# A change to a kernel

A Trainium2 kernel in Tile. Each change is traced through the code before it is run; then its result is given, and at the end why.

## The inputs

From the reference program:

~~~python
D_MODEL = 1024
BATCH = 1
SEQ = 256
DEPTH = 2
N_HEADS = 16
HEAD_DIM = 64
ATTN_DIM = N_HEADS * HEAD_DIM
ROT_DIM = HEAD_DIM // 4
ROPE_THETA = 500000.0
D_FF = 2816
FFN_RESIDUAL_WEIGHT = 0.5
N_A_LAYERS = DEPTH // 2
N_B_LAYERS = DEPTH - N_A_LAYERS
DILATION_PAIRS = ((128, 1), (512, 4), (2048, 16))
MOBA_BLOCK = 256
MOBA_TOPK = 3
MOBA_Q_CHUNK = 32
RMS_EPS = 1e-6
kernel_name = 'hybrid_dilated_moba_yoco'
_drawn_inputs = setup_inputs
def setup_inputs(seed: int = 0) -> dict:
    key = jax.random.key(seed)
    ks = jax.random.split(key, 18)
    f32 = jnp.float32
    def w(k, shape, fan_in):
        return jax.random.normal(k, shape, f32) * (fan_in ** -0.5)
    def gain(k, shape):
        return 1.0 + 0.02 * jax.random.normal(k, shape, f32)
    return {
        'x': jax.random.normal(ks[0], (BATCH, SEQ, D_MODEL), f32),
        'ffn1_norm': gain(ks[1], (DEPTH, D_MODEL)),
        'ffn1_w_gate': w(ks[2], (DEPTH, D_MODEL, D_FF), D_MODEL),
        'ffn1_w_up': w(ks[3], (DEPTH, D_MODEL, D_FF), D_MODEL),
        'ffn1_w_down': w(ks[4], (DEPTH, D_FF, D_MODEL), D_FF),
        'mix_norm': gain(ks[5], (DEPTH, D_MODEL)),
        'ffn2_norm': gain(ks[6], (DEPTH, D_MODEL)),
        'ffn2_w_gate': w(ks[7], (DEPTH, D_MODEL, D_FF), D_MODEL),
        'ffn2_w_up': w(ks[8], (DEPTH, D_MODEL, D_FF), D_MODEL),
        'ffn2_w_down': w(ks[9], (DEPTH, D_FF, D_MODEL), D_FF),
        'a_w_qkv': w(ks[10], (N_A_LAYERS, D_MODEL, 3 * ATTN_DIM), D_MODEL),
        'a_w_o': w(ks[11], (N_A_LAYERS, ATTN_DIM, D_MODEL), ATTN_DIM),
        'kv_norm': gain(ks[12], (D_MODEL,)),
        'kv_w': w(ks[13], (D_MODEL, 2 * ATTN_DIM), D_MODEL),
        'b_w_q': w(ks[14], (N_B_LAYERS, D_MODEL, ATTN_DIM), D_MODEL),
        'b_w_o': w(ks[15], (N_B_LAYERS, ATTN_DIM, D_MODEL), ATTN_DIM),
        'final_norm': gain(ks[16], (D_MODEL,)),
    }
def setup_inputs(seed=0):
    import zlib
    import numpy as np
    out = dict(_drawn_inputs(seed))
    spreads = {}
    factors = {'ffn1_norm': 4.464,
     'mix_norm': 6.527,
     'ffn2_norm': 5.076,
     'kv_norm': 8.0,
     'final_norm': 2.859}
    for name, (base, spread) in spreads.items():
        noise = np.random.default_rng([zlib.crc32(name.encode()), seed]).standard_normal(out[name].shape)
        drawn = base * np.exp(spread * noise) if base else spread * noise
        out[name] = __import__('jax').numpy.asarray(drawn.astype(out[name].dtype))
    for name, factor in factors.items():
        out[name] = (out[name] * factor).astype(out[name].dtype)
    return out
~~~

## The kernel

This version passes the check below.

~~~python
from contextlib import ExitStack
import numpy as np
import concourse.bass as bass
import concourse.tile as tile
from concourse import mybir
from concourse.masks import make_identity
from concourse._compat import with_exitstack
F32 = mybir.dt.float32
F32R = mybir.dt.float32r
AF = mybir.ActivationFunctionType
ALU = mybir.AluOpType
P = 128
S = 256
NT = S // P
D = 1024
KD = D // P
F = 2816
KF = F // P
H = 16
DH = 64
HG = 4
NG = H // HG
ROT = 16
HALF = ROT // 2
LEAD = 4
SEVEN = {f: {i: i + 1 for i in range(8)} for f in ("f20", "f21")}
SEVEN["f10"] = {0: 1, 1: 2, 2: 4, 4: 6, 5: 8, 7: 9}
SEVEN["f11"] = {0: 1, 1: 2, 3: 4, 4: 5, 5: 8, 6: 9, 7: 10}
EARLY = {"f10": {8 + 2 * i: 1 + i for i in range(4)}, "f20": {12: 6, 16: 7}, "f11": {6 + 2 * i: 1 + i for i in range(6)}, "f21": {12: 6, 16: 7}}
SPARE = {f: "x" if f == "f11" else "kx" for f in SEVEN}
EPS = 1e-6
SCALE = DH ** -0.5
BIG = 1e30
GAINS = [("ffn1_norm", 0), ("mix_norm", 0), ("ffn2_norm", 0), ("kv_norm", None),
         ("ffn1_norm", 1), ("mix_norm", 1), ("ffn2_norm", 1)]
def shape_constants():
    inv = np.float32(500000.0) ** (-np.arange(HALF, dtype=np.float32) / np.float32(HALF))
    ang = np.arange(S, dtype=np.float32)[:, None] * inv.astype(np.float32)[None, :]
    cos, sin = np.cos(ang).astype(np.float32), np.sin(ang).astype(np.float32)
    rot = np.zeros((NT, P, 2, ROT), np.float32)
    for t in range(NT):
        c, s = cos[t * P:(t + 1) * P], sin[t * P:(t + 1) * P]
        rot[t, :, 0] = np.concatenate([c, c], axis=1)
        rot[t, :, 1] = np.concatenate([-s, s], axis=1)
    diff = np.arange(S)[:, None] - np.arange(S)[None, :]
    causal = diff >= 0
    count = np.zeros((S, S), np.float32)
    for window, dil in ((128, 1), (512, 4), (2048, 16)):
        count += causal & (diff <= window) & (diff % dil == 0)
    masks = np.zeros((2, P, 3 * P), np.float32)
    for i, c in enumerate((count, causal.astype(np.float32))):
        with np.errstate(divide="ignore"):
            m = np.where(c > 0, np.log(np.maximum(c, 1)) / SCALE, -BIG).astype(np.float32)
        masks[i, :, :P] = m[:P, :P]
        masks[i, :, P:] = m[P:]
    return rot, masks
@with_exitstack
def trunk(ctx: ExitStack, tc: tile.TileContext, a: dict, out: bass.AP):
    nc = tc.nc
    PS = bass.MemoryType.PSUM
    const = ctx.enter_context(tc.tile_pool(name="const", bufs=1))
    rawp = ctx.enter_context(tc.tile_pool(name="rawp", bufs=4))
    wp = ctx.enter_context(tc.tile_pool(name="wp", bufs=8))
    xp = ctx.enter_context(tc.tile_pool(name="xp", bufs=1))
    ap_ = ctx.enter_context(tc.tile_pool(name="ap", bufs=22))
    ep = ctx.enter_context(tc.tile_pool(name="ep", bufs=5))
    pp = ctx.enter_context(tc.tile_pool(name="pp", bufs=2))
    sp = ctx.enter_context(tc.tile_pool(name="sp", bufs=4))
    accp = ctx.enter_context(tc.tile_pool(name="accp", bufs=5, space=PS))
    trp = ctx.enter_context(tc.tile_pool(name="trp", bufs=3, space=PS))
    dram = ctx.enter_context(tc.tile_pool(name="dram", bufs=1, space=bass.MemoryType.DRAM))
    def atile(shape, dt=F32, name="a"):
        return ap_.tile(shape, dt, tag="a", name=name)
    def acc(name):
        return accp.tile([P, 512], F32, tag="acc", name=name)
    def flat(ap):
        return ap.rearrange("p c n -> p (c n)")
    def parts_of(hi, lo, src, scale=1.0, later=None):
        def rest():
            if isinstance(scale, float):
                return nc.vector.tensor_sub(lo, src, hi.bitcast(F32))
            return nc.vector.scalar_tensor_tensor(lo, src, scale, hi.bitcast(F32), op0=ALU.mult, op1=ALU.subtract)
        first = nc.scalar.activation(hi, src, AF.Copy, scale=scale)
        (later or (lambda call: call()))(rest)
        return first
    def etile(name):
        return ep.tile([P, NT, S], F32, tag="e", name=name)
    def trt(name):
        return trp.tile([P, 512], F32, tag="tr", name=name)
    h = const.tile([P, NT, D], F32, name="h")
    gT = const.tile([P, len(GAINS) * KD], F32, name="gT")
    nc.scalar.dma_start(gT, a["gains"])
    BF16 = mybir.dt.bfloat16
    fill = atile([P, 512], BF16, name="fill")
    nc.vector.memset(fill, 1.0)
    busy = trt("busy")
    for i in range(8):
        nc.tensor.matmul(busy, fill[:, :P], fill, start=True, stop=True)
    ones = const.tile([P, P], F32, name="ones")
    nc.vector.memset(ones, 1.0)
    expo = const.tile([P, 1], F32, name="expo")
    nc.vector.memset(expo, -0.5)
    def table(func, after):
        scrap = sp.tile([P, 1], F32, tag="scrap", name="scrap")
        nc.scalar.activation(scrap, after, func, scale=0.0)
    table(AF.Silu, expo)
    ident = const.tile([P, P], F32, name="ident")
    make_identity(nc, ident)
    rot = const.tile([P, NT, 2, ROT], F32, name="rot")
    masks = const.tile([P, 2, 3 * P], F32, tag="late", name="masks")
    def late_constants():
        nc.sync.dma_start(rot, a["rot"].rearrange("t p c n -> p t c n"))
        nc.sync.dma_start(masks, a["masks"].rearrange("i p n -> p i n"))
    FREE = ((None, None), (None, None))
    def behind(ins, other):
        tc.add_manual_dep(ins.ins, other.ins.name, mybir.DependencyInfo(mybir.DependencyClass.NoSync, mybir.DependencyReason.DATA))
    def unit(name, k, n, srcs, later=FREE):
        raw = rawp.tile([P, k, n], F32, tag="raw", name=f"raw_{name}")
        for dst, src in srcs:
            loaded[:] = [nc.sync.dma_start(raw if dst is None else raw[:, :, dst], src)]
        return pieces_of(name, raw, k, n, later)
    def pieces_of(name, raw, k, n, later=FREE):
        pieces = []
        for j in range(0, k, 1024 // n):
            kk = min(1024 // n, k - j)
            wh = wp.tile([P, kk, n], F32R, tag="wh", name=f"wh_{name}_{j}")
            wl = wp.tile([P, kk, n], F32R, tag="wl", name=f"wl_{name}_{j}")
            r = raw[:, j:j + kk, :]
            parts = [nc.scalar.activation(wh, r, AF.Copy), nc.vector.tensor_sub(wl, r, wh.bitcast(F32))]
            firsts[:] = firsts[-1:] + parts[:1]
            for ins, other in zip(parts, later[bool(j)]):
                if other is not None:
                    behind(ins, other)
            for i in range(kk):
                pieces.append((wh[:, i, :], wl[:, i, :]))
        return pieces
    def rows(w, k0, k, c0, n):
        return w[k0 * P:(k0 + k) * P, c0:c0 + n].rearrange("(k p) n -> p k n", p=P)
    def product(accs, xh, xl, ws, first, last):
        for ac, (wh, wl) in zip(accs, ws):
            nc.tensor.matmul(ac, xh, wh, start=first(ac) if callable(first) else first, stop=False)
        for ac, (wh, wl) in zip(accs, ws):
            nc.tensor.matmul(ac, xh, wl, start=False, stop=False)
        for ac, (wh, wl) in zip(accs, ws):
            nc.tensor.matmul(ac, xl, wh, start=False, stop=last)
    def products_t(acs, wss, xs, first, last):
        for ac, ws in zip(acs, wss):
            for i, ((wh, wl), x) in enumerate(zip(ws, xs)):
                nc.tensor.matmul(ac, wh, flat(x), start=first and i == 0, stop=False)
        for ac, ws in zip(acs, wss):
            for i, ((wh, wl), x) in enumerate(zip(ws, xs)):
                nc.tensor.matmul(ac[:, :S], wl, x[:, 0, :], start=False, stop=last and i == len(ws) - 1)
    pairs, turned, firsts, loaded, powers = {}, [], [], [], []
    def gain(k, gi, name, src, tag="x"):
        if k % 2 == 0:
            pairs[tag] = xp.tile([P, 2, 2, S], F32R, tag=f"{tag}{k // 2}", name=f"x_{name}_{k}")
        x = pairs[tag][:, k % 2]
        g = gT[:, gi * KD + k:gi * KD + k + 1]
        rest = []
        turned[:] = [parts_of(x[:, 0, :], x[:, 1, :], src, g, rest.append), rest[0]()]
        return x
    class Rows:
        def __init__(self, xs):
            self.xs = xs
        def __getitem__(self, t):
            return [tuple(x[:, i, t * P:(t + 1) * P] for i in range(2)) for x in self.xs]
    class Norm:
        def __init__(self, gi, name, also=None):
            self.gi, self.name, self.also = gi, name, also
            self.x, self.x2, self.col, self.row, self.late, self.turns = [], [], None, None, [], []
        def scale(self, k, src):
            self.x.append(gain(k, self.gi, self.name, src))
        def queue(self, ins):
            if self.turns:
                behind(ins, self.turns[-1][1])
        def finish(self):
            v = sp.tile([P, NT], F32, tag="var", name=f"v_{self.name}")
            nc.vector.scalar_tensor_tensor(v, self.sums[:, :, 0], EPS, self.sums[:, :, 1], op0=ALU.add, op1=ALU.add)
            r = sp.tile([P, NT], F32, tag="rms", name=f"c_{self.name}")
            powers[:] = [nc.gpsimd.tensor_tensor(r, v, expo.to_broadcast([P, NT]), op=ALU.pow)]
            half = sp.tile([P, NT], F32, tag="half", name=f"half_{self.name}")
            self.queue(nc.vector.tensor_scalar_mul(half, r, 0.5))
            less = sp.tile([P, NT], F32, tag="less", name=f"less_{self.name}")
            self.queue(nc.vector.tensor_scalar_mul(less, r, -0.5))
            self.less = [less[:, t:t + 1] for t in range(NT)]
            self.col = [r[:, t:t + 1] for t in range(NT)]
            self.half = [half[:, t:t + 1] for t in range(NT)]
        def spread(self, bank=trt):
            ps = bank(f"row_{self.name}")[:, :S]
            for t in range(NT):
                if not t:
                    diag = etile(f"diag_{self.name}")[:, :, :P]
                self.queue(nc.vector.tensor_scalar_mul(diag[:, t], ident, self.col[t]))
                nc.tensor.matmul(ps[:, t * P:(t + 1) * P], ones, diag[:, t], start=True, stop=True)
            self.row = sp.tile([P, S], F32, tag="row", name=f"r_{self.name}", bufs=1)
            nc.vector.tensor_copy(self.row, ps)
        def part(self, t, c):
            if not c and not t:
                self.sums = sp.tile([P, NT, 2], F32, tag="sums", name=f"sums_{self.name}")
            junk = atile([P, 512], name=f"sq_{self.name}_{t}{c}")
            nc.scalar.activation(junk, h[:, t, c * 512:(c + 1) * 512], AF.Square, scale=D ** -0.5,
                                 accum_out=self.sums[:, t, c:c + 1])
        def turn(self, c):
            trs = []
            for j in range(2):
                tr = trt(f"x_{self.name}_{c}{j}")
                for i in range(2):
                    k = 4 * c + 2 * j + i
                    for t in range(NT):
                        nc.tensor.transpose(tr[:, (2 * i + t) * P:(2 * i + t + 1) * P], h[:, t, k * P:(k + 1) * P], ident)
                    src = tr[:, i * S:(i + 1) * S]
                    self.scale(k, src)
                    if self.also is not None:
                        self.x2.append(gain(k, self.also, f"{self.name}2", src, "kx"))
                self.turns.append(list(turned))
        def last(self):
            if self.late is not None:
                self.turn(1)
                self.late = None
                self.finish()
        def done(self, t, c):
            self.part(t, c)
            if (t, c) == (0, 1):
                self.turn(0)
    class Agenda:
        def __init__(self):
            self.now, self.calls = 0.0, []
            self.hot, self.behind = (), {}
        def mark(self, ins):
            self.behind[ins.ins.engine] = ins.ins.name
            return ins
        def queue(self, ins):
            name = self.behind.get(ins.ins.engine)
            if name is not None:
                tc.add_manual_dep(ins.ins, name, mybir.DependencyInfo(mybir.DependencyClass.NoSync, mybir.DependencyReason.DATA))
        def clear(self, ahead=1.4):
            for at, call, _ in self.calls:
                if call in self.hot and at <= self.now + ahead:
                    return at - self.now + 0.01
            return 0.0
        def after(self, wait, call, *args):
            self.calls.append((self.now + wait, call, args))
            self.calls.sort(key=lambda c: c[0])
        def soon(self, call):
            self.after(0.7, call)
        def freed(self, rest):
            self.after(0.7, lambda: self.mark(rest()))
        def run_next(self):
            at, call, args = self.calls.pop(0)
            self.now = max(self.now, at)
            call(*args)
        def run(self, steps):
            for cost in steps:
                if cost is None:
                    self.run_next()
                    continue
                self.now += cost
                while self.calls and self.calls[0][0] <= self.now:
                    self.run_next()
    class Pieces:
        def __init__(self, specs, agenda):
            self.specs, self.raws, self.parts, self.rest = specs, [], [], []
            self.agenda, self.asked = agenda, 0
        def load(self, u):
            while len(self.raws) <= min(u, len(self.specs) - 1):
                name, k, n, srcs = self.specs[len(self.raws)]
                raw = rawp.tile([P, k, n], F32, tag="raw", name=f"raw_{name}")
                for dst, src in srcs:
                    ins = nc.sync.dma_start(raw if dst is None else raw[:, :, dst], src)
                if len(self.raws) > 2:
                    copy_behind(ins)
                self.raws.append(raw)
        def split(self, i):
            end = 2 * len(self.specs)
            while self.asked <= min(i, end - 1):
                m = self.asked
                self.load(m // 2 + 2)
                self.asked += 1
                self.agenda.after(self.agenda.clear(), self.emit, m)
        def emit(self, i):
            end = 2 * len(self.specs)
            while len(self.parts) <= i:
                m = len(self.parts)
                u, j = divmod(m, 2)
                self.load(u + 2)
                name, k, n, _ = self.specs[u]
                k //= 2
                raw = self.raws[u][:, j * k:j * k + k]
                wh, wl = [wp.tile([P, k, n], F32R, tag=tag, name=f"{tag}_{name}_{j}") for tag in ("wh", "wl")]
                self.agenda.queue(nc.scalar.activation(wh, raw, AF.Copy))
                self.parts.append([(wh[:, r, :], wl[:, r, :]) for r in range(k)])
                self.rest.append(lambda wl=wl, raw=raw, wh=wh: self.agenda.queue(nc.vector.tensor_sub(wl, raw, wh.bitcast(F32))))
                while len(self.rest) > (m < end - 1):
                    self.rest.pop(0)()
        def __getitem__(self, i):
            self.split(i + LEAD)
            end = 2 * len(self.specs)
            self.emit(min(i + 1, end - 1))
            return self.parts[i]
    TURNED = [(0, 0, 0, 512), (1, 0, 0, 512), (0, 1, 0, 512), (1, 1, 0, 512)]
    STRAIGHT = [(0, 0, 0, 512), (0, 1, 0, 512), (1, 0, 0, 512), (1, 1, 0, 512)]
    def split(name, src, n):
        wh, wl = [wp.tile([P, n], F32R, tag=tag, name=f"{tag}_{name}") for tag in ("wh", "wl")]
        nc.scalar.activation(wh, src, AF.Copy)
        def rest():
            nc.vector.tensor_sub(wl, src, wh.bitcast(F32))
        return [(wh[:, i:i + 512], wl[:, i:i + 512]) for i in range(0, n, 512)], rest
    def weight_sums(raw):
        both = [raw[:, i, :].rearrange("p (c n) -> p c n", n=512) for i in range(2)]
        (t1, _), (t4, t2) = [(b[:, 0], b[:, 1]) for b in both]
        nc.vector.tensor_add(both[0], raw[:, :, 512:], raw[:, 0, :].rearrange("p (c n) -> p c n", n=512))
        nc.vector.tensor_add(t2, raw[:, 1, 512:], t1)
        nc.vector.tensor_add(t4, raw[:, 1, :512], t2)
    class Scratch:
        def __init__(self, name, w, us):
            self.w, self.us = w, us
            self.q = dram.tile([4, len(us), P, 512], F32, tag=f"q_{name}", name=f"q_{name}")
        def copy(self, i, other):
            for r in range(2):
                k = 2 * self.us[i] + r
                behind(nc.sync.dma_start(self.q[2 * r:2 * r + 2, i].rearrange("c p n -> p c n"), self.w[k * P:(k + 1) * P, :].rearrange("p (c n) -> p c n", n=512)),
                       other)
        def add(self, n):
            to, by = ((0, 1), (1, 3), (3, 0), (2, 3))[n]
            to, by = [self.q[i].rearrange("i (a b) n -> (i a) (b n)", b=4) for i in (to, by)]
            return nc.gpsimd.dma_start(to, by, accum_op=ALU.add, max_dma_last_dim=2048)
        def kept(self, i):
            return lambda r: self.q[2 * r:2 * r + 2, i].rearrange("c p n -> p c n")
    ready_of, copies, adds = {}, [], {}
    def scratch(name, w, us, ats):
        x = Scratch(f"{name}_{us[0]}", w, us)
        for i in range(len(us)):
            copies.append((x, i))
            ready_of.setdefault(name, {})[len(ready_of.get(name, {}))] = x.kept(i)
        for n, at in enumerate(ats):
            adds.setdefault(at, []).append((x, n))
    def copy_behind(other):
        if copies:
            x, i = copies.pop(0)
            x.copy(i, other)
    def add_at(at, other=None):
        for x, n in adds.pop(at, ()):
            ins = x.add(n)
            if other is not None:
                behind(ins, other)
    def pair_of_rows(name, w, u, needed=False):
        raw = rawp.tile([P, 2, D], F32, tag="raw", name=f"raw_{name}_{u}")
        if needed:
            nc.sync.dma_start(raw[:, 0, :512], w[2 * u * P:(2 * u + 1) * P, :512])
            nc.sync.dma_start(raw[:, 1, :], w[(2 * u + 1) * P:(2 * u + 2) * P, :])
        else:
            nc.sync.dma_start(raw, rows(w, 2 * u, 2, 0, D))
        return raw
    def sevenths(name, w, u, kept=None, home=None):
        raw = pair_of_rows(name, w, u, kept is not None)
        (b11,), one = split(f"{name}_{u}_a", raw[:, 0, :512], 512)
        one()
        (b21, b22), two = split(f"{name}_{u}_b", raw[:, 1, :], 1024)
        two()
        if kept is None:
            weight_sums(raw)
            both = [raw[:, i, :] for i in range(2)]
        elif home is None:
            raw = rawp.tile([P, 2, D], F32, tag="raw", name=f"raw_{name}_{u}_t")
            both = [raw[:, i, :] for i in range(2)]
        else:
            both = [xp.tile([P, D], F32, tag=f"x{home + i}", name=f"t_{name}_{u}_{i}") for i in range(2)]
        if kept is not None:
            for i in range(2):
                nc.sync.dma_start(both[i].rearrange("p (c n) -> p c n", n=512), kept(i))
        (w1, w3), three = split(f"{name}_{u}_c", both[0], 1024)
        three()
        (w4, w2), four = split(f"{name}_{u}_d", both[1], 1024)
        four()
        return b11, b21, b22, w1, w3, w2, w4
    def down(name, w, blocks, sums, scale, less, segs, done, tail=4, halved=False, ready={}, inside={}):
        seven = SEVEN[name[:3]]
        order = [u for u in range(KF // 2) if u not in seven.values()]
        order = [seven[i] if i in seven else order.pop(0) for i in range(KF // 2)]
        accs = {(t, c): acc(f"dn_{name}_{t}_{c}") for t, c, _, _ in segs}
        p1, p5, p7 = [trt(f"dn_{name}_p{i}") for i in (1, 5, 7)]
        p6 = acc(f"dn_{name}_p6")
        held, begun = [], []
        def begins(ac):
            new = all(ac is not b for b in begun)
            begun.append(ac)
            return new
        def lhs(k, t):
            return [blocks[k][:, i, t * P:(t + 1) * P] for i in range(2)]
        def cols(ws, c, o=0, n=512):
            return tuple(w[:, c * 512 + o:c * 512 + o + n] for w in ws)
        def close(t, c, ac, o=0, by=scale):
            hc = h[:, t, c * 512 + o:c * 512 + o + ac.shape[1]]
            nc.vector.scalar_tensor_tensor(hc, ac, by[t], hc, op0=ALU.mult, op1=ALU.add)
        def gather():
            close(0, 0, p1)
            u, v = [atile([P, 512], name=f"u_{name}_{i}") for i in range(2)]
            nc.scalar.activation(u, p1, AF.Copy)
            nc.vector.tensor_sub(u, p6, u)
            close(0, 1, u)
            close(0, 1, p5)
            nc.vector.tensor_add(v, p7, u)
            close(1, 0, v, by=less)
            close(1, 1, v)
            close(1, 1, p5)
        for i, u in enumerate(order):
            if i in inside:
                inside[i]()
            if i in seven:
                j = list(seven).index(i)
                b11, b21, b22, w1, w3, w2, w4 = sevenths(name, w, u, ready.get(j), None if j < 2 or SPARE[name[:3]] == "x" else 2 * (j % 2))
                a11, a12, a22 = lhs(2 * u, 0), lhs(2 * u + 1, 0), lhs(2 * u + 1, 1)
                s1, s2, s3, s4 = [[sums[j][:, i, n] for i in range(2)] for n in range(4)]
                last = j == len(seven) - 1
                for ac, x, b, mine in ((p1, a11, b11, True), (accs[0, 0], a12, b21, False), (accs[0, 1], s4, b22, False),
                                       (p5, s1, w1, True), (p7, s3, w3, True), (p6, s2, w2, True), (accs[1, 0], a22, w4, False)):
                    product([ac], *x, [b], begins, last and mine)
                if last:
                    gather()
                continue
            for n, ws in enumerate(unit(f"{name}_{u}", 2, D, [(None, rows(w, 2 * u, 2, 0, D))])):
                k = 2 * i + n
                if k < KF - tail:
                    for t in range(NT):
                        ends = halved and t == 1 and k == 2 * max(set(range((KF - tail) // 2)) - set(seven)) + 1
                        for cs in ([0], [1]) if ends else ([0, 1],):
                            product([accs[t, c] for c in cs], *lhs(2 * u + n, t), [cols(ws, c) for c in cs], begins, ends and cs == [1])
                else:
                    held.append((2 * u + n, ws, k == KF - tail, k == KF - 1))
        if halved:
            close(1, 1, accs[1, 1])
        for t, c, _, _ in segs:
            split_ = halved and (t, c) == (1, 1)
            for o, n in ((0, 256), (256, 256)) if split_ else ((0, 512),):
                ac = trt(f"dn_{name}_{t}_{c}_{o}")[:, :n] if split_ else accs[t, c]
                for k, ws, head, end in held:
                    product([ac], *lhs(k, t), [cols(ws, c, o, n)], split_ and head, end)
                close(t, c, ac, o)
                done(t, c, o, n)
    def joined(s, ac):
        first = nc.scalar.activation(s, ac[:, S:], AF.Copy)
        nc.vector.tensor_add(s, ac[:, :S], s)
        return first
    def ffn_blocks(name, wg, wu, wd, norm, opening=False):
        blocks, ready = [], ready_of.get(name, {})
        seven = SEVEN[name]
        pairs = list(seven.values())
        most = 4 if SPARE[name] == "x" else 8
        def both(f, pair):
            acs = [acc(f"{name}_{n}{f}") for n in "gu"]
            cols = slice(f % 2 * P, (f % 2 + 1) * P)
            products_t(acs, [[(wh[:, cols], wl[:, cols]) for wh, wl in w] for w in pair], norm.x, True, True)
            return acs
        def join(f, gate, up):
            if f % 2 == 0:
                joins[:] = [etile(f"j_{name}_{n}{f}") for n in "gu"]
            begun = [joined(s[:, f % 2], ac) for s, ac in zip(joins, (gate, up))]
            if f % 2:
                close(f // 2, *joins)
            return begun
        def close(p, g, u):
            nc.vector.tensor_mul(g, g, norm.row.rearrange("p (o s) -> p o s", o=1).to_broadcast([P, 2, S]))
            ins = nc.scalar.activation(g, g, AF.Silu)
            if units:
                behind(ins, firsts[-2])
            nc.vector.tensor_mul(g, g, u)
            for i in range(2):
                x = atile([P, 2, S], F32R, name=f"act_{name}_{2 * p + i}")
                parts_of(x[:, 0], x[:, 1], g[:, i])
                blocks.append(x)
            gs.append(g)
            if p in pairs[:most]:
                add_up(p, g)
        def add_up(u, g):
            s = pp.tile([P, 4, P], F32, tag="pT", name=f"s_{name}_{u}")
            a11, a21, a12, a22 = [g[:, i, t * P:(t + 1) * P] for i in range(2) for t in range(NT)]
            nc.vector.tensor_sub(s[:, 0], a21, a22)
            nc.vector.tensor_sub(s[:, 1], a11, s[:, 0])
            nc.vector.tensor_sub(s[:, 2], a21, a11)
            nc.vector.tensor_sub(s[:, 3], a12, s[:, 1])
            if len(sums) < 4:
                x = ap_.tile([P, 2, 4, P], F32R, tag=f"qk{'hl'[len(sums) % 2]}", name=f"sums_{name}_{u}", bufs=2)
            else:
                x = xp.tile([P, 2, 4, P], F32R, tag=f"{SPARE[name]}{len(sums) - 4}", name=f"sums_{name}_{u}")
            parts_of(x[:, 0], x[:, 1], s)
            sums.append(x)
        done, gs, sums, fresh, joins, units = [], [], [], [], [], []
        def close_all():
            if done and norm.row is None:
                norm.spread()
            for args in done:
                join(*args)
            done.clear()
        def open_four():
            fs = range(4)
            acs = [[(trt if i > 2 or (i == 2 and n == "u") else acc)(f"{name}_{n}{i}") for n in "gu"] for i in fs]
            xT = [xp.tile([P, 2, S], F32, tag=f"kx{i}", name=f"xT_{i}") for i in range(4)]
            raws = [[rawp.tile([P, 4, 512], F32, tag="raw", name=f"raw_{n}{i}") for n in "gu"] for i in range(2)]
            steps = [(0, 1), (1, 1), (2, 2), (4, 2), (6, 2)]
            for k, kk in steps:
                for queue, dst, src in ((nc.sync, xT[k // 2][:, k % 2:k % 2 + kk], a["xT"][:, k:k + kk, :]),
                                        (nc.sync, raws[k // 4][0][:, k % 4:k % 4 + kk], rows(wg, k, kk, 0, 512)),
                                        (nc.sync, raws[k // 4][1][:, k % 4:k % 4 + kk],
                                         rows(wu, k, kk, 0, 512))):
                    queue.dma_start(dst, src)
            nc.sync.dma_start(h, a["x"].rearrange("(t p) d -> p t d", p=P))
            ws = {}
            def wide(k, i, b):
                nc.tensor.matmul(acs[i][b], ws[k][b][0][:, i * P:(i + 1) * P], flat(norm.x[k]), start=k == 0, stop=False)
            def narrow(k, i, b):
                nc.tensor.matmul(acs[i][b][:, :S], ws[k][b][1][:, i * P:(i + 1) * P], norm.x[k][:, 0, :],
                                 start=False, stop=k == KD - 1)
            for k, kk in steps:
                ks = range(k, k + kk)
                for i in ks:
                    norm.scale(i, xT[i // 2][:, i % 2, :])
                if k % 2 == 0:
                    tiles = [[wp.tile([P, 2, 512], F32R, tag=tag, name=f"{tag}_{n}0_{k}") for tag in ("wh", "wl")] for n in "gu"]
                for (wh, wl), raw in zip(tiles, raws[k // 4]):
                    part, raw = slice(k % 2, k % 2 + kk), raw[:, k % 4:k % 4 + kk]
                    nc.scalar.activation(wh[:, part], raw, AF.Copy)
                    nc.vector.tensor_sub(wl[:, part], raw, wh[:, part].bitcast(F32))
                for i in ks:
                    ws[i] = [(wh[:, i % 2], wl[:, i % 2]) for wh, wl in tiles]
                if k + kk < KD:
                    for i in ks:
                        for call in (wide, narrow):
                            for b in range(2):
                                for f in fs:
                                    call(i, f, b)
            for c in range(2):
                for t in range(NT):
                    norm.part(t, c)
            norm.late = None
            norm.finish()
            for f in fs:
                for call in (wide, narrow):
                    for i in ks:
                        for b in range(2):
                            call(i, f, b)
                if f == 1:
                    norm.spread(acc)
                    units.append([unit(f"{name}_{n}4", KD, S, [(None, rows(w, 0, KD, 4 * P, S))]) for n, w in (("g", wg), ("u", wu))])
                for ins in join(f, *acs[f]):
                    if f == 3:
                        behind(ins, firsts[-2])
        if opening:
            open_four()
        for f in range(4 if opening else 0, KF, 2):
            later = [FREE] * 2
            if f == 2 and name in ("f20", "f21"):
                later = [((None, None), (norm.turns[1][0], norm.turns[2][1])), ((None, None), norm.turns[3])]
            elif f == 2 and name == "f11":
                later = [(norm.turns[3], norm.turns[3])] * 2
            ws = zip(*(units.pop() if units else
                       [unit(f"{name}_{n}{f}", KD, S, [(None, rows(w, 0, KD, f * P, S))], turn)
                        for n, w, turn in (("g", wg, later[0]), ("u", wu, later[1]))]))
            if f == 0:
                acs = [[(trt if i and n == "u" else acc)(f"{name}_{n}{i}") for n in "gu"] for i in range(2)]
                for k, pair in enumerate(ws):
                    if k == 1:
                        norm.last()
                    for i in range(2):
                        for ac, (wh, wl) in zip(acs[i], pair):
                            cols = slice(i * P, (i + 1) * P)
                            products_t([ac], [[(wh[:, cols], wl[:, cols])]], norm.x[k:k + 1], k == 0, k == KD - 1)
                if norm.col is None:
                    norm.finish()
                done += [(i, *acs[i]) for i in range(2)]
                continue
            pair = list(zip(*ws))
            if name == "f20" and f > 2:
                copy_behind(loaded[0])
            if f == 4:
                add_at(name, powers[0])
            for raw, kept in fresh:
                nc.sync.dma_start(kept, raw)
            fresh.clear()
            if f in EARLY[name]:
                j = EARLY[name][f]
                u = pairs[j]
                raw = pair_of_rows(f"{name}_s", wd, u)
                weight_sums(raw)
                sums_ = dram.tile([P, 2, D], F32, tag=f"t_{name}_{u}", name=f"t_{name}_{u}")
                ready[j] = lambda i, x=sums_: x[:, i, :].rearrange("p (c n) -> p c n", n=512)
                fresh.append((raw, sums_))
            for i in (f, f + 1):
                acs = both(i, pair)
                close_all()
                done.append((i, *acs))
        close_all()
        inside = {1 + i + i // 2: lambda u=u: add_up(u, gs[u]) for i, u in enumerate(pairs[most:])}
        return blocks, sums, ready, inside
    def ffn(name, layer, which, norm, after, opening=False):
        wg, wu, wd = (a[f"ffn{which}_w_{n}"][layer] for n in ("gate", "up", "down"))
        blocks, sums, ready, inside = ffn_blocks(name, wg, wu, wd, norm, opening)
        if which == 1:
            table(AF.Exp, blocks[-1][:, 0, 0:1].bitcast(F32))
        down(f"{name}_d", wd, blocks, sums, norm.half, norm.less, TURNED, lambda t, c, o, n: after.done(t, c),
             ready=ready, inside=inside)
    def out_x(name, pieces, base, blocks, norm, tail=3):
        accs = [acc(f"ot_{name}_{t}{c}") for t, c, _, _ in TURNED]
        def step(i, k, ws):
            t, c, _, _ = TURNED[i]
            product([accs[i]], *[blocks[k][:, j, t * P:(t + 1) * P] for j in range(2)],
                    [tuple(w[:, c * 512:(c + 1) * 512] for w in ws)], k == 0, k == KD - 1)
        for k in range(KD - tail):
            ws = pieces[base + k][0]
            while len(blocks) <= k:
                yield None
            for i in range(4):
                step(i, k, ws)
                yield 0.68
        held = [(k, pieces[base + k][0]) for k in range(KD - tail, KD)]
        while len(blocks) < KD:
            yield None
        for i, (t, c, _, _) in enumerate(TURNED):
            for k, ws in held:
                step(i, k, ws)
            hc = h[:, t, c * 512:(c + 1) * 512]
            nc.vector.tensor_add(hc, accs[i], hc)
            norm.done(t, c)
    def rotate(v, t, name):
        n = v.shape[1]
        cs = rot[:, t, 0:1, :].to_broadcast([P, n, ROT])
        sn = rot[:, t, 1:2, :].to_broadcast([P, n, ROT])
        ta = sp.tile([P, n, ROT], F32, tag="rota", name=f"ra_{name}", bufs=2)
        tb = sp.tile([P, n, ROT], F32, tag="rotb", name=f"rb_{name}", bufs=2)
        nc.vector.tensor_mul(ta, v[:, :, :ROT], cs)
        nc.vector.tensor_mul(tb[:, :, :HALF], v[:, :, HALF:ROT], sn[:, :, :HALF])
        nc.vector.tensor_mul(tb[:, :, HALF:], v[:, :, :HALF], sn[:, :, HALF:])
        nc.vector.tensor_add(v[:, :, :ROT], ta, tb)
    def attention(agenda, operands, mask, name, blocks, late):
        segs = [slice(t * P, t * P + (t + 1) * P) for t in range(NT)]
        owns = [slice(i * DH, (i + 1) * DH) for i in range(2)]
        sms, pTs, outs, heads = {}, {}, {}, []
        def scores(p):
            g, b = divmod(p, HG // 2)
            (hi, lo), _ = operands(g)
            ps = [trt(f"s_{name}{p}_{i}") for i in range(2)]
            for t, seg in enumerate(segs):
                for n, (q, k) in enumerate(((hi, hi), (hi, lo), (lo, hi))):
                    for i, own in enumerate(owns):
                        nc.tensor.matmul(ps[i][:, seg], q[own, b, t, :],
                                         k[own, 2 + b].rearrange("p t n -> p (t n)")[:, :(t + 1) * P],
                                         start=n == 0, stop=n == 2)
            nm = sp.tile([P, 2, NT], F32, tag="nm", name=f"nm_{name}{p}")
            ls = sp.tile([P, 2, NT], F32, tag="ls", name=f"ls_{name}{p}")
            for i in range(2):
                sm = sms[p, i] = atile([P, 3 * P], name=f"sm_{name}{p}_{i}")
                for t, seg in enumerate(segs):
                    agenda.mark(nc.vector.tensor_tensor_reduce(sm[:, seg], ps[i][:, seg], mask[:, seg], scale=-SCALE, scalar=3e38,
                                                               op0=ALU.add, op1=ALU.min, accum_out=nm[:, i, t:t + 1]))
                agenda.after(0.7 + 0.7 * i + late * (p == H // 2 - 1), soften, sm, nm[:, i], ls[:, i], late and p == H // 2 - 1)
        def soften(sm, nm, ls, queue):
            for t, seg in enumerate(segs):
                ins = nc.scalar.activation(sm[:, seg], sm[:, seg], AF.Exp, bias=nm[:, t:t + 1], scale=-1.0,
                                           accum_out=ls[:, t:t + 1])
                if queue:
                    agenda.queue(ins)
            agenda.after(1.3, scale, sm, ls)
        def scale(sm, ls):
            nc.vector.reciprocal(ls, ls)
            for t, seg in enumerate(segs):
                ins = nc.gpsimd.tensor_scalar(sm[:, seg], sm[:, seg], ls[:, t:t + 1], None, op0=ALU.mult)
            heads.append(ins)
            add_at(len(heads), ins)
            if len(heads) == H:
                for at in sorted(at for at in adds if isinstance(at, int)):
                    add_at(at, ins)
        def turn(p, i):
            tr = trt(f"pt_{name}{p}_{i}")[:, :3 * P]
            for n in range(3):
                nc.tensor.transpose(tr[:, n * P:(n + 1) * P], sms[p, i][:, n * P:(n + 1) * P], ident)
            pT = pTs[p, i] = pp.tile([P, 2, 3 * P], F32R, tag="pT", name=f"pT_{name}{p}_{i}")
            agenda.mark(parts_of(pT[:, 0], pT[:, 1], tr, later=agenda.freed))
        def values(p, own_heads=range(2)):
            g, b = divmod(p, HG // 2)
            vs = operands(g)[1]
            if own_heads[0] == 0:
                outs[p] = etile(f"o_{name}{p}")[:, 0]
            s = outs[p]
            for i in own_heads:
                pT = pTs[p, i]
                po = (acc if i == own_heads[0] else trt)(f"po_{name}{p}_{i}").rearrange("p (n s) -> p n s", n=2)
                v0, v1 = [flat(v[:, 2 * b + i]) for v in vs]
                nc.tensor.matmul(po, v0, pT[:, :, :S], start=True, stop=False)
                nc.tensor.matmul(po[:, :, P:], v1, pT[:, :, S:], start=False, stop=True)
                nc.scalar.activation(s[owns[i]], po[DH:, 0], AF.Copy)
                agenda.soon(lambda i=i, po=po: close(p, i, s, po))
        def close(p, i, s, po):
            for n in range(2):
                nc.vector.tensor_add(s[owns[i]], po[:DH, n], s[owns[i]])
            if i == 1:
                x = atile([P, 2, S], F32R, name=f"oT_{name}{p}")
                agenda.after(1.4, lambda: parts_of(x[:, 0], x[:, 1], s, later=lambda rest: agenda.soon(lambda: arrived(x, rest))))
        def arrived(x, rest):
            rest()
            blocks.append(x)
            if len(blocks) == KD:
                table(AF.Silu, x[:, 0, 0:1].bitcast(F32))
        return scores, turn, values
    def mixer(name, segs, plan, wo, mask, after, late=0.0):
        n = HG * DH
        blocks, heads, qks, vss = [], {}, {}, {}
        specs = []
        for i, (norm, x, parts) in enumerate(segs):
            ends = [0]
            for part in parts:
                ends.append(ends[-1] + part[3])
            for k0 in range(0, KD, 4):
                specs.append((f"{''.join(part[0] for part in parts)}{name}{i}_{k0}", 4, ends[-1],
                              [(slice(at, at + c), rows(w, k0, 4, c0, c)) for at, (_, w, c0, c, _) in zip(ends, parts)]))
        base = 2 * len(specs)
        specs += [(f"{name}o_{u}", 2, D, [(None, rows(wo, 2 * u, 2, 0, D))]) for u in range(KD // 2)]
        agenda = Agenda()
        pieces = Pieces(specs, agenda)
        scores, turn, values = attention(agenda, lambda g: (qks[g], vss.get(g)), mask, name, blocks, late)
        def turns(p):
            for i in range(2):
                turn(p, i)
        agenda.hot = (scores, turns)
        def turn_in(g, t):
            if t == 0:
                qks[g] = [ap_.tile([P, 4, NT, P], F32R, tag=f"qk{i}", name=f"qk{i}_{name}{g}", bufs=2) for i in "hl"]
            tr = trt(f"qt_{name}{g}_{t}")
            for i, kind in enumerate("qk"):
                s = heads[kind, g, t].rearrange("p a b -> p (a b)")
                for k in range(2):
                    at = (2 * i + k) * P
                    nc.tensor.transpose(tr[:, at:at + P], s[:, k * P:(k + 1) * P], ident)
            agenda.mark(parts_of(*[x[:, :, t, :] for x in qks[g]], tr.rearrange("p (k n) -> p k n", n=P), later=agenda.freed))
            if t == NT - 1:
                for wait, step, p in plan[g]:
                    if step == "v" and p < 4:
                        for i in range(2):
                            agenda.after(wait + 1.5 * i, values, p, [i])
                    else:
                        agenda.after(wait, {"s": scores, "t": turns, "v": values}[step], p)
        def evacuate(i, t, r, ac, parts):
            at, turned = 0, []
            wide = sum(c for kind, _, _, c, _ in parts if kind != "v")
            if wide:
                rt = atile([P, wide // DH, DH], name=f"rt_{name}{i}_{t}")
                nc.scalar.activation(flat(rt), ac[:, :wide], AF.Copy, scale=r)
                agenda.soon(lambda: rotate(rt, t, f"{name}{i}_{t}"))
            for kind, _, _, c, first in parts:
                for j in range(c // n):
                    src = ac[:, at:at + n]
                    if kind == "v":
                        v = atile([P, HG, 2, DH], F32R, name=f"vs_{name}{first + j}_{t}")
                        vss.setdefault(first + j, []).append(v)
                        parts_of(v[:, :, 0], v[:, :, 1], src.rearrange("p (j d) -> p j d", d=DH), r, later=agenda.soon)
                    else:
                        heads[kind, first + j, t] = rt[:, at // DH:at // DH + HG]
                        turned.append(first + j)
                    at += n
            for g in sorted(set(turned)):
                if ("q", g, t) in heads and ("k", g, t) in heads:
                    agenda.after(3.2, turn_in, g, t)
        def projections():
            for i, (norm, x, parts) in enumerate(segs):
                acs = [acc(f"{''.join(part[0] for part in parts)}_{name}{i}_{t}") for t in range(NT)]
                for k0 in range(0, KD, 4):
                    for t in range(NT):
                        if i == 0 and k0 == 0 and t == 1:
                            for seg in segs:
                                seg[0].last()
                        for k in range(k0, k0 + 4):
                            w = pieces[4 * i + k // 2][k % 2]
                            product([acs[t]], *x[t][k], [w], k == 0, k == KD - 1)
                            yield 0.68
                        if k0 + 4 == KD:
                            if norm.col is None:
                                norm.finish()
                            evacuate(i, t, norm.col[t], acs[t], parts)
        agenda.run(projections())
        agenda.run(out_x(f"{name}o", pieces, base, blocks, after))
    n0, n1, n2 = Norm(0, "n0"), Norm(1, "n1"), Norm(2, "n2")
    n3, n5, n6 = Norm(4, "n3", 3), Norm(5, "n5"), Norm(6, "n6")
    ffn("f10", 0, 1, n0, n1, opening=True)
    late_constants()
    xs = Rows(n1.x)
    w, n = a["a_w_qkv"][0], HG * DH
    qk = [(n1, xs, [("q", w, g * n, n, g), ("k", w, H * DH + g * n, n, g)]) for g in range(NG)]
    v = [(n1, xs, [("v", w, 2 * H * DH + g * n, 2 * n, g)]) for g in (0, 2)]
    def steps(g):
        return [(3.0, "s", 2 * g), (8.0, "s", 2 * g + 1), (11.0, "t", 2 * g), (13.8, "v", 2 * g),
                (16.5, "t", 2 * g + 1), (19.3, "v", 2 * g + 1)]
    def ending(at):
        return [(at + 2.8 * i + wait, step, 4 + i) for i in range(4) for wait, step in ((0.0, "t"), (2.4, "v"))]
    def scratches(name, w, *ats):
        us = list(SEVEN[name].values())
        for i, at in enumerate(ats):
            scratch(name, w, us[3 * i:3 * i + 3], at)
    scratches("f20", a["ffn2_w_down"][0], (4, 6, 8, 10), (12, 14, 16, 17))
    mixer("a", [qk[0], v[0], qk[1], qk[2], qk[3], v[1]],
          [steps(0), steps(1), [(2.5, "s", 4), (7.0, "s", 5)], [(2.2, "s", 6), (5.7, "s", 7)] + ending(7.4)],
          a["a_w_o"][0], masks[:, 0, :], n2, late=1.6)
    ffn("f20", 0, 2, n2, n3)
    ffn("f11", 1, 1, n3, n5)
    xkv, xq = Rows(n3.x2), Rows(n5.x)
    wq, wkv = a["b_w_q"][0], a["kv_w"]
    kv = [(n3, xkv, [("k", wkv, g * n, n, g), ("v", wkv, H * DH + g * n, n, g)]) for g in range(2)]
    q = [(n5, xq, [("q", wq, g * n, 2 * n, g)]) for g in (0, 2)]
    k2, v2 = [(n3, xkv, [(kind, wkv, c0 + 2 * n, 2 * n, 2)]) for kind, c0 in (("k", 0), ("v", H * DH))]
    scratches("f21", a["ffn2_w_down"][1], (2, 4, 6, 8), (10, 12, "f21", "f21"))
    mixer("b", [kv[0], q[0], kv[1], k2, q[1], v2],
          [steps(0), steps(1), [], [(2.0 + 2.3 * i, "s", 4 + i) for i in range(4)] + ending(7.4)],
          a["b_w_o"][0], masks[:, 1, :], n6)
    gfin = const.tile([P, D], F32, tag="late", name="gfin")
    nc.sync.dma_start(gfin, a["final_norm"].rearrange("(o d) -> o d", o=1).to_broadcast([P, D]))
    wd = a["ffn2_w_down"][1]
    blocks, sums, ready, inside = ffn_blocks("f21", a["ffn2_w_gate"][1], a["ffn2_w_up"][1], wd, n6)
    parts = [[], []]
    outs = [[None, None] for t in range(NT)]
    def finish_part(t, c, o, n):
        part = sp.tile([P, 1], F32, tag="ssqf", name=f"ssq_{t}_{c}_{o}", bufs=5)
        junk = atile([P, 512], name=f"sq_{t}_{c}_{o}")[:, :n]
        src = h[:, t, c * 512 + o:c * 512 + o + n]
        nc.scalar.activation(junk, src, AF.Square, scale=D ** -0.5, accum_out=part)
        parts[t].append(part)
        if o == 0:
            outs[t][c] = atile([P, 512], name=f"out_{t}_{c}")
        nc.vector.tensor_mul(outs[t][c][:, o:o + n], src, gfin[:, c * 512 + o:c * 512 + o + n])
        if c * 512 + o + n == D:
            finish(t)
    def finish(t):
        v = sp.tile([P, 1], F32, tag="varf", name=f"var_{t}")
        nc.gpsimd.tensor_scalar(v, parts[t][0], parts[t][1], EPS, op0=ALU.add, op1=ALU.add)
        for part in parts[t][2:]:
            nc.gpsimd.tensor_tensor(v, v, part, op=ALU.add)
        r = sp.tile([P, 1], F32, tag="rmsf", name=f"rms_{t}")
        nc.gpsimd.tensor_tensor(r, v, expo, op=ALU.pow)
        nc.scalar.activation(outs[t][0], outs[t][0], AF.Copy, scale=r)
        nc.vector.tensor_scalar_mul(outs[t][1], outs[t][1], r)
        for c in range(2):
            (nc.scalar, nc.sync)[c].dma_start(out[0, t * P:(t + 1) * P, c * 512:(c + 1) * 512], outs[t][c])
    down("f21_d", wd, blocks, sums, n6.half, n6.less, STRAIGHT, finish_part, halved=True, ready=ready, inside=inside)
_INS = ["ffn1_w_gate", "ffn1_w_up", "ffn1_w_down", "ffn2_w_gate", "ffn2_w_up", "ffn2_w_down",
        "a_w_qkv", "a_w_o", "kv_w", "b_w_q", "b_w_o", "final_norm"]
def kernel(**inputs):
    import concourse.bacc as bacc
    from concourse.bass_utils import run_bass_kernel_spmd
    nc = bacc.Bacc("TRN2", target_bir_lowering=False, num_devices=1, dynamic_dma_scratch_size=1024)
    rot, masks = shape_constants()
    x = np.asarray(inputs["x"])[0]
    xT = x.T.reshape(KD, P, S).transpose(1, 0, 2)
    rows = [np.asarray(inputs[n] if layer is None else inputs[n][layer]) for n, layer in GAINS]
    gains = np.concatenate([g.reshape(KD, P) for g in rows]).T
    arrays, args = {}, {}
    for name, v in [(n, inputs[n]) for n in _INS] + [("x", x), ("xT", xT), ("gains", gains), ("rot", rot), ("masks", masks)]:
        v = np.ascontiguousarray(v)
        arrays[f"in_{name}_dram"] = v
        args[name] = nc.dram_tensor(f"in_{name}_dram", v.shape, mybir.dt.from_np(v.dtype), kind="ExternalInput").ap()
    out = nc.dram_tensor("out_0_dram", (1, S, D), F32, kind="ExternalOutput").ap()
    with tile.TileContext(nc) as tc:
        trunk(tc, args, out)
    r = run_bass_kernel_spmd(nc, [arrays], core_ids=[0])
    return r.results[0]["out_0_dram"]
~~~

## The check

Each version is built for the chip and then run in the instruction-level simulator with its race detector on. The run must end, and the outputs must be finite and agree with the reference within bounds. A version can fail by a data race, a semaphore race, a deadlock, NaN or inf, wrong values, a read of memory that it has not written, or a refusal by the build. The simulator fills memory that was never written with NaN and refuses most reads of bytes that still belong to an earlier tile. Tile gives a tile its slot at its first write; tiles of one tag take their slots in the order in which the code first writes them, while other ready work may be reordered; a deadlock over slots is found when the kernel is built.

## Change 1, to the kernel above

~~~diff
--- before.py
+++ after.py
@@ -23,10 +23,9 @@
 ROT = 16
 HALF = ROT // 2
 LEAD = 4
-SEVEN = {f: {i: i + 1 for i in range(8)} for f in ("f20", "f21")}
+SEVEN = {f: {i: i + 1 for i in range(8)} for f in ("f20", "f11", "f21")}
 SEVEN["f10"] = {0: 1, 1: 2, 2: 4, 4: 6, 5: 8, 7: 9}
-SEVEN["f11"] = {0: 1, 1: 2, 3: 4, 4: 5, 5: 8, 6: 9, 7: 10}
-EARLY = {"f10": {8 + 2 * i: 1 + i for i in range(4)}, "f20": {12: 6, 16: 7}, "f11": {6 + 2 * i: 1 + i for i in range(6)}, "f21": {12: 6, 16: 7}}
+EARLY = {"f10": {8 + 2 * i: 1 + i for i in range(4)}, "f20": {14: 6, 18: 7}, "f11": {6 + 2 * i: 3 + i for i in range(5)}, "f21": {12: 6, 16: 7}}
 SPARE = {f: "x" if f == "f11" else "kx" for f in SEVEN}
 EPS = 1e-6
 SCALE = DH ** -0.5
@@ -571,7 +570,7 @@
             pair = list(zip(*ws))
             if name == "f20" and f > 2:
                 copy_behind(loaded[0])
-            if f == 4:
+            if f == (10 if name == "f20" else 4):
                 add_at(name, powers[0])
             for raw, kept in fresh:
                 nc.sync.dma_start(kept, raw)
@@ -797,6 +796,7 @@
     mixer("a", [qk[0], v[0], qk[1], qk[2], qk[3], v[1]],
           [steps(0), steps(1), [(2.5, "s", 4), (7.0, "s", 5)], [(2.2, "s", 6), (5.7, "s", 7)] + ending(7.4)],
           a["a_w_o"][0], masks[:, 0, :], n2, late=1.6)
+    scratches("f11", a["ffn1_w_down"][1], ["f20"] * 4)
     ffn("f20", 0, 2, n2, n3)
     ffn("f11", 1, 1, n3, n5)
     xkv, xq = Rows(n3.x2), Rows(n5.x)
~~~

### Trace

1. Diff, hunk by hunk.
 - `SEVEN["f11"]` becomes `{i: i + 1 for i in range(8)}`: pairs 1..8 instead of 1, 2, 4, 5, 8, 9, 10. This touches the sums tiles (tags `qkh`, `qkl`, `x0`..), the retained `gs` tiles (tag `e`), and `order` in `down`.
 - `EARLY["f20"]` moves to f = 14 and 18. `EARLY["f11"]` becomes {6:3, 8:4, 10:5, 12:6, 14:7}. This touches `rawp` and DRAM `t_` tiles.
 - `add_at(name, ...)` fires at f = 10 for f20 and at f = 4 otherwise.
 - `scratches("f11", a["ffn1_w_down"][1], ["f20"] * 4)` adds one `Scratch` (DRAM tag `q_f11_1`), three copies, and four adds under the key "f20".

2. Are the f11 scratches filled before use? `*ats` holds one list, so `us[0:3]` = 1, 2, 3 and `ready_of["f11"]` = {0, 1, 2}. Mixer a has 16 specs, so `len(self.raws) > 2` gives 13 calls to `copy_behind`, which drain f20's six copies. In f20, `if name == "f20" and f > 2` then pops the three new copies at f = 4, 6, 8. The adds come at f = 10, after all three in code order, and Tile tracks accesses to the DRAM tile. `behind(ins, powers[0])` joins two Pool instructions, and `powers[0]` is n2's, set at f = 0. The weight is layer 1's `ffn1_w_down`, the same as `wd` in f11. This place closes.

3. Is every `j` of f11 in `ready`? 0..2 come from the scratch and 3..7 from EARLY, with u = 4..8. The last f11 store is queued at f = 14 and flushed at f = 16. For f20, f = 18 flushes at f = 20, the last trip, because `for raw, kept in fresh` runs before the loop ends. Closed.

4. Do the sums have homes? `SPARE["f11"]` is "x", so `most` = 4. Pairs 1..4 take `qkh`/`qkl` during `ffn_blocks`. Pairs 5..8 take `x0`..`x3`, 4096 B per partition each, the same as the `gain` tiles. `inside` has keys 1, 2, 4, 5, and the sums are used at steps 4..7, so the index order holds.

5. What must stay alive until then? `add_up(p, g)` runs inside `close` only for `p in pairs[:most]`. For 5, 6, 7, 8 it is `lambda u=u: add_up(u, gs[u])`, called in `down`. So g5, g6, g7 and g8 cannot be released before `down`. They are `etile`s: `ep` has `bufs=5`, tag "e", and each pair first writes two of them, `j_g` and `j_u`.
 - Pair 6: g5 held, plus g6 and u6: three slots.
 - Pair 8: g5, g6, g7 held, plus g8 and u8: five slots, just fits; u8 is freed after `tensor_mul(g, g, u)`.
 - Pair 9 (f = 18, 19): g5..g8 hold four and g9 takes the fifth. u9 has no slot until one of g5..g8 is released.
 The old late pairs were 8, 9, 10: at pair 10 the count was g8, g9, g10, u10 = four.

6. Can `add_up(5)` run early and free g5? It writes `x0` through `parts_of(x[:, 0], x[:, 1], s)`. `xp` has `bufs=1`, and `x0` holds `n3.x` for k = 0, 1. Every `both(i, pair)` reads that through `norm.x`, up to block 21. So g5's release waits for block 21's matmuls.

7. Can block 21's matmuls finish without u9? `accp` has five slots and each block takes two.
 - gate18 and gate19 can be joined into g9 and released.
 - up18 and up19 stay, since `joined` on the up side needs u9.
 - The three remaining slots go to gate20, up20 and gate21, whose joins are behind u9 too: j_g20 is another "e" tile, first written after u9.
 - up21 needs a sixth slot, which does not exist.
 So up21's matmuls wait for up18's slot, which waits for u9. u9 waits for the release of g5..g8, and the first of these, `add_up(5)`, waits for `x0`, which up21's matmuls still have to read. The cycle is closed.

8. Is there a way round by reordering? First writes within a tag follow code order, so u9 cannot be passed over, and `x0` has a single slot. Releasing g6, g7 or g8 instead needs `x1`..`x3`, which the same block 21 matmuls read. No schedule escapes.

9. The rest of f11's `down` needs no new bank: seven products end at j = 7, and units 0, 9, 10 follow, with 9 and 10 held.

10. Weighing: copies, adds, readiness and sums homes all close. The "e" slots do not. Four retained `gs` tiles leave one of five slots for pair 9's two tiles, and their release depends on matmuls behind that pair. The forecast is a slot deadlock, found when the kernel is built, before any simulated value exists.

Verdict before the run: it deadlocks (chance of passing: 4 in 100).

### Result

The version passed the check. It also gave the right result on a Trainium2 chip.

## Why change 1 passed

A near version produced NaN or inf:

~~~text
NonfiniteError: q_f11_1_3218 has 131072 nan elements, 66.66666666666666%
~~~

From that version to this one:

~~~diff
--- before.py
+++ after.py
@@ -571,5 +571,5 @@
             if name == "f20" and f > 2:
                 copy_behind(loaded[0])
-            if f == 4:
+            if f == (10 if name == "f20" else 4):
                 add_at(name, powers[0])
             for raw, kept in fresh:
~~~

The near version broke at the new scratch `q_f11_1`. Its three copies leave `copies` one per trip under `if name == "f20" and f > 2`, at f = 4, 6 and 8, and its four adds sit under the key "f20". `if f == (10 if name == "f20" else 4)` issues those adds at f = 10, after the last copy in code order.

The near version used `if f == 4`. There `copy_behind` had run once when `add_at` followed, so only the first of three units had been written. One of the four planes holds 3 × 128 × 512 = 196608 elements. The message's 131072 NaN elements are two units of 65536, which is 66.67%. The first add reads planes 0 and 1, both in that state; the message does not say which one it counts.

The deciding rule comes from the code and the message: the dependencies that Tile itself draws from tracked accesses order an add only behind a write already traced.

The retained `g` tiles fit as well. `add_up` reads `g` only in four `tensor_sub` calls into `s`, tag `pT`, in a pool with `bufs=2`. The subtractions for pairs 5 and 6 can run early and free two "e" slots for pair 9.

The trace in hindsight. Step 6 went wrong: "So g5's release waits for block 21's matmuls." It assumed that writing `x0` is what reads g5. The printed `add_up` reads `g` in `nc.vector.tensor_sub(s[:, 0], a21, a22)` and the three calls after it; `parts_of(x[:, 0], x[:, 1], s)` reads `s`, not `g`. With two `pT` slots, g5 and g6 can be released while `x0` and `x1` still hold `n3.x`, because other ready work may be reordered.

Pair 9 then needs g7, g8, g9 and u9: four of five slots. Steps 7 and 8 fall with step 6, since u9 does not wait for up21, and releasing g6 does not need `x1`. Step 5 was already wrong that the four "cannot be released before `down`": they are last read by code traced in `down`, but g5 and g6 can be released earlier, so its five at pair 8 is only the count without early release.

Step 2 traced copies at f = 4, 6, 8 and adds at f = 10 correctly, and this is the place the near version shows to be fragile. Step 10 let the false cycle outweigh it.

To carry over. When more tiles are kept for deferred work, find the last instruction that reads the kept tile itself, and whether an intermediate tile with free slots lets that instruction run early, before calling a slot cycle. When copies into a scratch are spread over loop trips, compare the trip of the last copy with the trip of the first add.
